# A change to a kernel

A Trainium2 kernel in Tile. Each change is traced through the code before it is run; then its result is given, and at the end why.

## The inputs

From the reference program:

~~~python
D_MODEL = 2048
BATCH = 1
SEQ = 128
DEPTH = 1
DEC_BATCH = 1
DEC_SEQ = 512
PAST_LEN = 128
GRID_W = 64
D_MIX = D_MODEL
D_A = D_MIX // 2
HEAD_A = 64
N_HEADS_A = D_A // HEAD_A
D_B = D_MIX - D_A
N_GROUPS_B = 8
HEAD_B = D_B // N_GROUPS_B
CHUNK = 128
DECAY_LORA = 64
A_LORA = 64
GATE_LORA = 160
C_SHIFT = 3 * D_A + DECAY_LORA + A_LORA + GATE_LORA
P_IN = C_SHIFT + 2 * D_B
D_FF = -(-8 * D_MODEL // (3 * 256)) * 256
RMS_EPS = 1e-6
GN_EPS = HEAD_A * 1e-5
LN_EPS = 1e-5
F32 = jnp.float32
kernel_name = 'hymba_rwkv7_gmlp_flow_step'
_drawn_inputs = setup_inputs
def setup_inputs(seed: int = 0) -> dict:
    key = jax.random.key(seed)
    ks = jax.random.split(key, 32)
    nrm = lambda k, shape, s: jax.random.normal(k, shape, F32) * s
    L = DEPTH
    return {
        'x_prompt': nrm(ks[0], (BATCH, SEQ, D_MODEL), 1.0),
        'x_sample': nrm(ks[1], (DEC_BATCH, DEC_SEQ, D_MODEL), 1.0),
        'state_rwkv': nrm(ks[2], (DEC_BATCH, DEPTH, 2, N_HEADS_A, HEAD_A, HEAD_A), 1.0),
        'c': nrm(ks[3], (DEC_BATCH, D_MODEL), 1.0),
        'c_ctx': nrm(ks[4], (D_MODEL,), 1.0),
        'w_mod': nrm(ks[5], (L, D_MODEL, 6 * D_MODEL), 0.5 * D_MODEL ** -0.5),
        'b_mod': nrm(ks[6], (L, 6 * D_MODEL), 0.02),
        'norm1_g': 1.0 + nrm(ks[7], (L, D_MODEL), 0.05),
        'w_in': nrm(ks[8], (L, D_MODEL, P_IN), D_MODEL ** -0.5),
        'mu_shift': jax.random.uniform(ks[9], (L, 4, C_SHIFT), F32, 0.0, 0.5),
        'w0': jax.random.uniform(ks[10], (L, 2, D_A), F32, -4.0, 1.0),
        'w2': nrm(ks[11], (L, 2, DECAY_LORA, D_A), 0.5 * DECAY_LORA ** -0.5),
        'a0': nrm(ks[12], (L, 2, D_A), 0.5),
        'a2': nrm(ks[13], (L, 2, A_LORA, D_A), 0.5 * A_LORA ** -0.5),
        'g2': nrm(ks[14], (L, GATE_LORA, D_A), GATE_LORA ** -0.5),
        'k_k': 0.85 + nrm(ks[15], (L, D_A), 0.05),
        'k_a': 1.0 + nrm(ks[16], (L, D_A), 0.05),
        'r_k': nrm(ks[17], (L, N_HEADS_A, HEAD_A), 0.1),
        'gn_w': 1.0 + nrm(ks[18], (L, N_HEADS_A, HEAD_A), 0.05),
        'gn_b': nrm(ks[19], (L, N_HEADS_A, HEAD_A), 0.02),
        'gmlp_ln_g': 1.0 + nrm(ks[20], (L, N_GROUPS_B, HEAD_B), 0.05),
        'gmlp_ln_b': nrm(ks[21], (L, N_GROUPS_B, HEAD_B), 0.02),
        'w_spatial': nrm(ks[22], (L, N_GROUPS_B, CHUNK, CHUNK), CHUNK ** -0.5),
        'b_spatial': 1.0 + nrm(ks[23], (L, N_GROUPS_B, CHUNK), 0.05),
        'w_out': nrm(ks[24], (L, D_MIX, D_MODEL), D_MIX ** -0.5),
        'norm2_g': 1.0 + nrm(ks[25], (L, D_MODEL), 0.05),
        'w_ffn_gate': nrm(ks[26], (L, D_MODEL, D_FF), D_MODEL ** -0.5),
        'w_ffn_up': nrm(ks[27], (L, D_MODEL, D_FF), D_MODEL ** -0.5),
        'w_ffn_down': nrm(ks[28], (L, D_FF, D_MODEL), D_FF ** -0.5),
        'final_norm_g': 1.0 + nrm(ks[29], (D_MODEL,), 0.05),
    }
def setup_inputs(seed=0):
    import zlib
    import numpy as np
    out = dict(_drawn_inputs(seed))
    spreads = {}
    factors = {'gn_w': 7.082,
     'gn_b': 21.765,
     'gmlp_ln_g': 7.976,
     'gmlp_ln_b': 31.368,
     'b_spatial': 7.773,
     'norm2_g': 4.023}
    for name, (base, spread) in spreads.items():
        noise = np.random.default_rng([zlib.crc32(name.encode()), seed]).standard_normal(out[name].shape)
        drawn = base * np.exp(spread * noise) if base else spread * noise
        out[name] = __import__('jax').numpy.asarray(drawn.astype(out[name].dtype))
    for name, factor in factors.items():
        out[name] = (out[name] * factor).astype(out[name].dtype)
    return out
~~~

## The kernel

This version passes the check below. Parts that the changes do not touch are left out, as marked.

~~~python
import itertools
import math
from contextlib import ExitStack
import concourse.bass as bass
import concourse.tile as tile
from concourse import mybir
from concourse.masks import make_identity
from concourse._compat import with_exitstack
F32 = mybir.dt.float32
F32R = mybir.dt.float32r
BF16 = mybir.dt.bfloat16
AF = mybir.ActivationFunctionType
# ... lines 13 to 16 left out
P = 128
D = 2048
KB = D // P
T = 640
NT = T // P
HALF = T // 2
# ... lines 23 to 31 left out
DFF = 5632
NFF = DFF // P
# ... lines 34 to 78 left out
F_R, F_G, F_X, F_Z, F_T, REC = 0, 128, 256, 384, 512, 576
# ... lines 80 to 118 left out
    def __init__(self, pool, bufs=1):
        self.pool, self.bufs, self.past = pool, bufs, {}
    def tile(self, shape, dtype, name, tag=None, bufs=None):
        kw = dict(tag=tag) if tag else {}
        t = self.pool.tile(shape, dtype, name=name, **kw, **({"bufs": bufs} if bufs else {}))
        old = self.past.setdefault(tag or name, [])
        old.append(t.tensor.name)
        if len(old) > (bufs or self.bufs):
            PRED[t.tensor.name] = old[-1 - (bufs or self.bufs)]
        return t
# ... lines 129 to 137 left out
        self.pool, self.tag, self.bufs, self.live = pool, tag, bufs, []
# ... lines 139 to 142 left out
    def tile(self, shape, dtype, name):
        assert self.free()
        t = self.pool.tile(shape, dtype, tag=self.tag, name=name, bufs=self.bufs)
        self.live.append([t, False])
        return t
# ... lines 148 to 161 left out
    def tile(self, shape, dtype, name):
        tag = self.idle.pop(0)
        t = self.pool.tile(shape, dtype, tag=tag, name=name)
        self.busy[id(t)] = tag, t
        return t
# ... lines 167 to 172 left out
        self.rest, self.of = rest, {tag: pool for pool, tags in homes for tag in tags.split()}
    def tile(self, shape, dtype, name, tag=None, **kw):
        t = dict(tag=tag) if tag else {}
        return self.of.get(tag or name, self.rest).tile(shape, dtype, name=name, **t, **kw)
# ... lines 177 to 270 left out
def flow_step(ctx: ExitStack, tc, x_prompt, x_sample, state_rwkv, c, c_ctx, w_mod, b_mod,
# ... lines 272 to 285 left out
    dp = ctx.enter_context(tc.tile_pool(name="dram", bufs=1, space=DRAM))
# ... lines 287 to 318 left out
    d_op = dp.tile([NFF // 2, 7, P, HALF], F32, name="d_op")
    d_os = dp.tile([NFF // 2, 3, P, 2, HALF], F32, name="d_os")
# ... lines 321 to 351 left out
    def chain(made):
        for a, b in zip(made, made[1:]):
            tc.add_manual_dep(b.ins, a.ins.name, mybir.DependencyInfo(
                mybir.DependencyClass.NoSync, mybir.DependencyReason.DATA), reason="chain")
# ... lines 356 to 367 left out
    with ExitStack() as ph:
# ... lines 369 to 474 left out
        def products(kbs):
            n, first, last = len(kbs), kbs[0] == 0, kbs[-1] == KB - 1
            for b, col in enumerate(FIRST):
# ... lines 478 to 482 left out
                for hf in range(2):
                    dst = early[b][:, HALF * hf:HALF * hf + HALF]
                    if b in KEEP:
                        if first:
                            kept[b, hf] = pe.tile([P, HALF], F32, tag="kept", name="kept", bufs=4)
                        win(kept[b, hf], kbs, hi, lo, hf, first, last)
                        if last:
                            S.copy(dst, kept[b, hf])
                    else:
                        ps = pe.tile([P, HALF], F32, tag="big", name="big", bufs=2)
                        win(ps, kbs, hi, lo, hf, True, True)
                        if first:
                            S.copy(dst, ps)
                        else:
                            V.tensor_add(dst, ps, dst)
# ... lines 498 to 506 left out
        mods = lambda kbs: itertools.chain(modulation(1, kbs), modulation(0, kbs))
# ... lines 508 to 519 left out
        for before, kbs in zip(SEGS, SEGS[1:]):
# ... lines 521 to 553 left out
    for (dst, a, n) in ((slice(0, 24), C_MU, 24), (slice(24, 26), C_MU2, 2), (slice(26, 27), C_MU3, 1)):
        V.tensor_add(c0c[:, dst], prm[:, a:a + n], prm[:, a + n:a + 2 * n])
        V.tensor_add(c0l[:, dst], prm[:, a + 2 * n:a + 3 * n], prm[:, a + 3 * n:a + 4 * n])
# ... lines 557 to 609 left out
    def shifted(dst, pr, b, n=P):
        dst, pr = dst[:n, :], pr[:n, :]
        for (lo, hi, v) in SEG:
            yield oS.activation(dst[:, lo:hi], pr[:, lo:hi], AF.Copy, scale=(c0c if v else c0l)[:n, b:b + 1])
        def add(o, i, m):
            return oV.scalar_tensor_tensor(out=o, in0=i, scalar=mucol(m, b)[:n, :], in1=o, op0=ALU.mult, op1=ALU.add)
        d3, q3 = v3(dst), v3(pr)
        yield add(d3[:, :, 1:CH], q3[:, :, 0:CH - 1], 0)
        yield add(d3[:, :, 0:CH - 1], q3[:, :, 1:CH], 1)
        yield add(dst[:, 576:577], pr[:, 575:576], 0)
        yield add(dst[:, 575:576], pr[:, 576:577], 1)
        yield add(dst[:, CH:LAT], pr[:, 0:LAT - CH], 2)
        yield add(dst[:, 0:LAT - CH], pr[:, CH:LAT], 3)
# ... lines 623 to 645 left out
    def turned(src, dst, name):
        for (t0, t1) in ((0, 4), (4, 5)):
            yield slots.free
            ps = slots.tile([P, 4, P], F32, name)
            yield [oT.transpose(ps[:, t - t0, :], src[:, t * P:(t + 1) * P], ident) for t in range(t0, t1)]
            yield oS.copy(dst[:, t0:t1, :], ps[:, 0:t1 - t0, :])
# ... lines 652 to 670 left out
    def take_k(pr, p, read):
# ... lines 672 to 678 left out
        sq = bk.tile([P, T], F32, tag="t1", name="sqk", bufs=2)
# ... lines 680 to 687 left out
        rb = bp.tile([P, NT, 2, CH], F32, tag="t2", name="rb", bufs=1)
# ... lines 689 to 698 left out
        for d in range(2):
            rev = (lambda ap: ap[:, :, ::-1]) if d else (lambda ap: ap)
            last = 0 if d else CH - 1
            sg = bk.tile([P, T], F32, tag="t1", name="sg", bufs=2)
            tha = bp.tile([P, T], F32, tag="t3", name="tha", bufs=1)
            for hf in range(2):
                s = slice(HALF * hf, HALF * hf + HALF)
                for h, dst in enumerate((sg, tha)):
# ... lines 707 to 711 left out
                    yield oS.activation(dst[:, s], ps, AF.Tanh, scale=0.5, bias=w0h[:, c:c + 1])
# ... lines 713 to 715 left out
            L = bp.tile([P, T], F32, tag="t2", name="L", bufs=1)
# ... lines 717 to 720 left out
            gam = bk.tile([P, T], F32, tag="t1", name="gam", bufs=2)
# ... lines 722 to 735 left out
            f = fs if d == 0 else bk.tile([P, T], F32, tag="t1", name="f", bufs=2)
# ... lines 737 to 801 left out
    def turned_x(p, d, X):
        for (c0, c1) in ((0, 4), (4, 8), (8, NCH)):
# ... lines 804 to 810 left out
            dst = d_S[p, :, d, c0:c1, F_X:F_X + P]
            yield oQ.dma_start(dst[:, :, 0:CH], XT[:, 0:c1 - c0, 0:CH])
            for h in range(2):
                yield oQ.dma_start(dst[hsl(h), :, CH:P], XT[osl(h), 0:c1 - c0, CH:P])
# ... lines 815 to 877 left out
    def take_gu(uu, g, read):
# ... lines 879 to 883 left out
        for (t0, t1) in ((0, 4), (4, 5)):
            yield slots.free
            ps = slots.tile([P, 4, P], F32, "psp")
            yield [oT.matmul(ps[:, t - t0, :], vt[:, t, :], wspT, start=True, stop=True) for t in range(t0, t1)]
            yield oV.tensor_tensor(out=sp[:, t0:t1, :], in0=ps[:, 0:t1 - t0, :],
                                  in1=bsp.unsqueeze(1).to_broadcast([P, t1 - t0, P]), op=ALU.add)
# ... lines 890 to 1031 left out
    parts, praw, ended = {}, [], {}
# ... lines 1033 to 1049 left out
    def parted():
        for n in range(N0, len(pieces)):
# ... lines 1052 to 1060 left out
            parts[n] = hi, lo
    def wides():
        for n in range(N0, len(pieces)):
            b, q = pieces[n]
            yield lambda: n in parts
            hi, lo = parts.pop(n)
# ... lines 1067 to 1097 left out
    big, slots = Ring(Kept(pb), "big", 3), Slots(Kept(pk), "g", 4)
    with tc.manual_schedule(engines={getattr(mybir.EngineType, e) for e in ("PE", "DVE", "Activation", "Pool", "SP")}):
# ... lines 1100 to 1102 left out
        plan.add(parted(), lambda: 1 if len(parts) < 1 else 6)
# ... lines 1104 to 1123 left out
    xau, xal = (xax.enter_context(tc.tile_pool(name=n, bufs=1, side="right")) for n in ("xau", "xal"))
    class xap:
        @staticmethod
        def tile(shape, dtype, tag, name):
            pool = xau if tag in UPPER else xal
            return pool.tile(shape, dtype, tag=tag, name=name)
    UPPER = [f"x1_{m}" for m in range(6)] + ["rs2"]
    x1T = [xap.tile([P, T], F32, tag=f"x1_{m}", name="x1T") for m in reversed(range(KB))][::-1]
    rsp = xap
# ... lines 1133 to 1164 left out
    def add_out(m, halves, hf=None):
        for (lo, hi, v) in ((0, HALF, 0), (HALF, LAT, 0), (LAT, T, 1)):
            if hf is not None and lo // HALF != hf:
                continue
            dst = x1T[m][:, lo:hi]
            o = HALF * (lo // HALF)
            V.scalar_tensor_tensor(out=dst, in0=halves[lo // HALF][:, lo - o:hi - o], scalar=modc[2][:, m, v:v + 1],
                                   in1=dst, op0=ALU.mult, op1=ALU.add)
    with ExitStack() as ph:
# ... lines 1174 to 1178 left out
        py = ph.enter_context(tc.tile_pool(name="py", bufs=1, space=PSUM))
# ... lines 1180 to 1326 left out
        def finish(p):
# ... lines 1328 to 1377 left out
            for (a, b) in hv:
# ... lines 1379 to 1382 left out
                        TE.matmul(ps[hsl(h), cc - a, :], u.Y[hsl(h), 1, cc, :], I2[hsl(h), :], start=True, stop=True)
                dst = v3(bv)[:, a:b, :]
                V.scalar_tensor_tensor(out=dst, in0=ps, scalar=prm[:, C_GW + p:C_GW + p + 1],
                                       in1=dst, op0=ALU.mult, op1=ALU.add)
            for hf in range(2):
                yield
                s = slice(HALF * hf, HALF * hf + HALF)
                ps = po.tile([P, HALF], F32, tag="g", name="pG2")
                four = ((g2h[:, 0, :], gh), (g2h[:, 0, :], gl), (g2l, gh), (g2h[:, 1, :], gq))
                for i, (l, r) in enumerate(four):
                    TE.matmul(ps, l, r[:, s], start=i == 0, stop=i == 3)
                V.scalar_tensor_tensor(out=bv[:, s], in0=bv[:, s], scalar=gb2[:, p:p + 1],
                                       in1=ps, op0=ALU.add, op1=ALU.mult)
            nc.sync.dma_start(d_o[p], bv)
            dump(f"o{p}", bv)
        def wout_b():
            for q in range(2):
                for kb in range(8 + 4 * q, 12 + 4 * q):
                    o_load(kb)
                    yield 0.1
                for m in range(KB):
                    if q == 0:
                        xc = x1T[m].rearrange("p (t n) -> p t n", n=P)
                        for t0, src in ((0, x_sample[0]), (4, x_prompt[0])):
                            n = src.shape[0] // P
                            load = nc.sync.dma_start(xc[:, t0:t0 + n, :],
                                                     src[:, m * P:(m + 1) * P].rearrange("(q t) c -> t q c", t=P))
                            behind(load, done_m[m - 3, 0] if m >= 4 else ended[len(pieces) - 4 + m].made)
                    for n, c in enumerate(wout(m, q)):
                        if q == 0 and n in (2, 6):
                            t0, t1 = ((0, 4), (4, 5))[n // 4]
                            ps = po.tile([P, 4, P], F32, tag="g", name="pxT")
                            for t in range(t0, t1):
                                TE.transpose(ps[:, t - t0, :], xc[:, t, :], ident)
                            S.copy(xc[:, t0:t1, :], ps[:, 0:t1 - t0, :])
                            yield 0.4
                        yield c
        load_s0(0)
        load_s0(1)
        for _ in range(4):
            load_next()
        m3 = Mixer()
        m3.add(wout_b(), 0.8 + 16 * 7.2)
        m3.run(4.0 + 8.0)
        for _ in range(NREC - 4):
            load_next()
        act, ends, nxt, gate = [], [], 0, gates()
        hops = OFF * (NPAIR - 1) + 26
        for hop in range(hops):
            for x in list(ends):
                if next(x[1], 0) == 0:
                    ends.remove(x)
            if hop >= 10:
                next(gate, None)
            if hop == OFF * nxt and nxt < NPAIR:
                act.append((nxt, recur(nxt)))
                nxt += 1
            for p, gen in sorted(act, key=lambda x: 2 - (hop - OFF * x[0]) % 3):
                if next(gen, None) is None:
                    act.remove((p, gen))
                    ends.append((p, finish(p)))
            m3.run(m3.left / (hops - hop - WTAIL))
        assert not act
        for kb in range(ends[0][0]):
            o_load(kb)
        while ends:
            for x in list(ends):
                if next(x[1], 0) == 0:
                    ends.remove(x)
                    o_load(x[0])
            m3.run(1.2)
        m3.drain()
    cbx.close()
    xcx, xdx, gux = ExitStack(), ExitStack(), ExitStack()
    dh = ctx.enter_context(tc.tile_pool(name="dh", bufs=1))
    gu = gux.enter_context(tc.tile_pool(name="gu", bufs=2))
    xdp = xdx.enter_context(tc.tile_pool(name="xdp", bufs=1))
    X = {}
    t1, t2 = slice(0, HALF), slice(HALF, T)
    PORD = (1, 2, 3, 7, 5, 6, 4)
# ... lines 1463 to 1469 stand in the diff
            x = xap.tile([P, 2, HALF], F32R, tag=SPARE[3 * (m - 4) + (3, 7, 6).index(i)], name="xo")
        else:
            k = m if i in (3, 6, 7) else j
            x = xpool(i, k).tile([P, 2, HALF], F32R, tag=f"xo{i}_{k}", name="xo")
        S.copy(x[:, 0, :], src)
        V.tensor_sub(x[:, 1, :], src, x[:, 0, :].bitcast(F32))
        X[i, j] = x
    rs = rsp.tile([P, T], F32, tag="rs2", name="rs2")
    def first_half(j):
        for kb in (j, j + 8):
            x = x1T[kb]
            G.tensor_tensor(out=x[:, t1], in0=x[:, t1], in1=rs[:, t1], op=ALU.mult)
            V.tensor_scalar(x[:, t1], x[:, t1], modc[4][:, kb, 0:1], modc[3][:, kb, 0:1], op0=ALU.mult, op1=ALU.add)
# ... lines 1483 to 1489 stand in the diff
            for w, k0 in ((w_ffn_gate, 0), (w_ffn_gate, 8), (w_ffn_up, 0), (w_ffn_up, 8)):
                pool, bufs = (gus[0], RAWB) if gus else (st, 3)
                raw = pool.tile([P, 4, P], F32, tag="raw", name="raw", bufs=bufs)
                f, r0 = ORDER[n], (k0 + 4 * q) * P
                nc.sync.dma_start(raw, w[0, r0:r0 + 512, f * P:f * P + P].rearrange("(k p) n -> p k n", p=P))
                PW.append(raw)
                yield
    first = load_plain()
    turn4 = itertools.cycle(range(4))
    def parts(raw, nk=4):
        pool, kw = (gus[-1], dict(bufs=1)) if gus and next(turn4) == 3 else (st, {})
        hi = pool.tile([P, 4, P], F32R, tag="hi", name="hi", **kw)
        lo = pool.tile([P, 4, P], F32R, tag="lo", name="lo", **kw)
        S.copy(hi[:, 0:nk], raw[:, 0:nk])
        V.tensor_sub(lo[:, 0:nk], raw[:, 0:nk], hi[:, 0:nk].bitcast(F32))
        return hi, lo
    with ExitStack() as ph:
        np_ = ph.enter_context(tc.tile_pool(name="np", bufs=2))
        pss = ph.enter_context(tc.tile_pool(name="pss", bufs=1, space=PSUM))
        pb2 = ph.enter_context(tc.tile_pool(name="pb2", bufs=2, space=PSUM))
        ones = np_.tile([P, P], F32, name="ones", bufs=1)
        V.memset(ones, 1.0)
        V.tensor_scalar_add(modc[4], modc[4], 1.0)
        V.tensor_tensor(out=modc[4], in0=modc[4],
                        in1=prm[:, C_N2:C_N2 + KB].unsqueeze(2).to_broadcast([P, KB, 2]), op=ALU.mult)
        ss = [pss.tile([P, HALF], F32, name=f"ss{hf}") for hf in range(2)]
        sqs = []
        def stats():
            hf, m, sq = sqs.pop(0)
            TE.matmul(ss[hf], ones, sq, start=(m == 0), stop=(m == KB - 1))
            if m == KB - 1:
                s = slice(HALF * hf, HALF * hf + HALF)
                V.tensor_scalar(rs[:, s], ss[hf], 1.0 / D, RMS_EPS, op0=ALU.mult, op1=ALU.add)
                S.activation(rs[:, s], rs[:, s], AF.Sqrt)
                V.reciprocal(rs[:, s], rs[:, s])
        def fetched_w():
            for n in range(4 * KB):
                raw = st.tile([P, 4, P], F32, tag="raw", name="raw", bufs=3)
                m, q = divmod(n % (2 * KB), 2)
                nc.sync.dma_start(raw, w_out[0, 4 * q * P:(4 * q + 4) * P, m * P:(m + 1) * P].rearrange("(k p) n -> p k n", p=P))
                pool, kw = (np_, dict(bufs=1)) if n % 4 == 3 else (st, {})
                hi = pool.tile([P, 4, P], F32R, tag="hi", name="hi", **kw)
                lo = pool.tile([P, 4, P], F32R, tag="lo", name="lo", **kw)
                S.copy(hi, raw)
                V.tensor_sub(lo, raw, hi.bitcast(F32))
                yield hi, lo
        pieces_w = fetched_w()
        soon = [next(pieces_w) for _ in range(2)]
        for hf in range(2):
            s = slice(HALF * hf, HALF * hf + HALF)
            for m in range(KB):
                pool = pbig if m % 2 == 0 else pb2
                ps = pool.tile([P, HALF], F32, tag="big", name="big")
                for q in range(2):
                    hi, lo = soon.pop(0)
                    soon.extend(itertools.islice(pieces_w, 1))
                    for k in range(4):
                        kb = 4 * q + k
                        TE.matmul(ps, hi[:, k, :], o_hi[kb][:, s], start=(kb == 0), stop=False)
                        TE.matmul(ps, hi[:, k, :], o_lo[kb][:, s], start=False, stop=False)
                        TE.matmul(ps, lo[:, k, :], o_hi[kb][:, s], start=False, stop=(kb == 7))
                if hf and m == KB - 1:
                    for _ in range(3):
                        next(first)
                if len(sqs) > hf:
                    stats()
                add_out(m, [ps, ps], hf)
                nc.sync.dma_start(d_x1[m][:, s], x1T[m][:, s])
                sq = np_.tile([P, HALF], F32, tag="sq2", name="sq2", bufs=3)
                S.activation(sq, x1T[m][:, s], AF.Square)
                sqs.append((hf, m, sq))
                if hf and m % 2:
                    first_half(m // 2)
        for _ in range(2):
            READY.append(parts(PW.pop(0)))
        while sqs:
            stats()
    obx.close()
    xcp = xcx.enter_context(tc.tile_pool(name="xcp", bufs=1, side="right"))
    def second_half(j):
        for kb, i in ((j, 5), (j + 8, 4)):
            x = x1T[kb]
            V.tensor_tensor(out=x[:, t2], in0=x[:, t2], in1=rs[:, t2], op=ALU.mult)
            for (lo, hi, v) in ((HALF, LAT, 0), (LAT, T, 1)):
                S.activation(x[:, lo:hi], x[:, lo:hi], AF.Identity, scale=modc[4][:, kb, v:v + 1],
                             bias=modc[3][:, kb, v:v + 1])
            operand(i, j, x[:, t2])
    def sums(j):
        a11, a21, a12, a22 = x1T[j][:, t1], x1T[j][:, t2], x1T[j + 8][:, t1], x1T[j + 8][:, t2]
        s3 = gu.tile([P, HALF], F32, tag="s3", name="s3")
        V.tensor_sub(s3, a11, a21)
        operand(7, j, s3)
        V.tensor_add(a21, a21, a22)
        V.tensor_sub(a11, a21, a11)
        operand(6, j, a11)
        V.tensor_sub(a12, a12, a11)
        operand(3, j, a12)
    pP = ctx.enter_context(tc.tile_pool(name="pP", bufs=8, space=PSUM))
    hooks, lag = [], [LAG]
    def tick():
        while len(hooks) > lag[0]:
            hooks.pop(0)()
    def combined(out, a, b, nk=4):
        for o, p, q in zip(out, a, b):
            G.tensor_tensor(out=o[:, 0:nk], in0=p[:, 0:nk], in1=q[:, 0:nk], op=ALU.subtract)
    CP, DONE = {}, {}
    def plain(e):
        n, q, hs = PLAIN[e]
        for u in range(2):
            for b in range(2):
                hi, lo = READY.pop(0)
                next(loads, None)
# ... lines 1602 to 1608 stand in the diff
                    ps, i = CP[n, u, h], ((1, 2), (5, 4))[h][b]
                    for k in range(4):
                        xk = X[i, 4 * q + k]
                        m = DONE.get((n, u, h), 0)
                        DONE[n, u, h] = m + 3
                        TE.matmul(ps, hi[:, k, :], xk[:, 0, :], start=m == 0, stop=False)
                        TE.matmul(ps, hi[:, k, :], xk[:, 1, :], start=False, stop=False)
# ... lines 1616 to 1627 stand in the diff
        for j in range(4, 8):
            second_half(j)
        plain(2)
        plain(3)
        for j in range(4):
            second_half(j)
        for j in JORD[:2]:
            sums(j)
        for n in range(2):
            plain_out(n, 0)
        plain(4)
        plain(5)
        for j in JORD[2:4]:
            sums(j)
        plain(6)
        for j in JORD[4:]:
# ... lines 1644 to 1652 stand in the diff
    def seven(b11, b12, b21, b22, x, hook, nk=4, bank=fresh, last=True, then=()):
        def combine(out, a, b):
            combined(out, a, b, nk)
        t3 = [st.tile([P, 4, P], F32, tag="raw", name="t3", bufs=3) for _ in b11]
        combine(t3, b22, b12)
        combine(b12, b12, b11)
        src = {1: b11, 2: b21, 3: b22, 7: t3, 5: b12, 6: b22, 4: b21}
        order = [raw for i in PORD for raw in src[i]]
        order, ready = order[len(ahead):], ahead[:]
        ahead.clear()
        while len(ready) < 2:
            ready.append(parts(order.pop(0), nk))
        then = list(then)
        for o, i in enumerate(PORD):
            ps, filled = bank(i)
            nq = len(b11)
            for q in range(nq):
                hi, lo = ready.pop(0)
                if order:
                    ready.append(parts(order.pop(0), nk))
                elif then:
                    step = then.pop(0)
                    ahead.append(parts(WD[step], CHK[steps[step[0]][0]]))
                for k in range(nk):
                    xk = x(i, 4 * q + k)
                    f, l = q == 0 and k == 0 and not filled, q == nq - 1 and k == nk - 1 and last
                    TE.matmul(ps, hi[:, k, :], xk[:, 0, :], start=f, stop=False)
                    TE.matmul(ps, hi[:, k, :], xk[:, 1, :], start=False, stop=False)
                    TE.matmul(ps, lo[:, k, :], xk[:, 0, :], start=False, stop=l)
            if i == 3:
                combine(b22, b22, b12)
                combine(b21, b21, b22)
            if last:
                hooks.append(lambda o=o, ps=ps: hook(o, ps))
            tick()
            yield o
    tags = lambda *js: itertools.cycle([f"x1_{j}" for j in js])
    wtags, stags, ctags = tags(13, 2, 11, 10, 4, 3, 12, 5, 14, 15), tags(8, 1, 0, 9), tags(6, 7, 0, 8)
    starts = [sum(CHK[:c]) for c in range(len(CHK))]
    steps = [(c, n) for c in range(len(CHK)) for n in (range(8) if c % 2 == 0 else range(7, -1, -1))]
    WD, XD = {}, {}
    def load_down(s):
        if s < len(steps):
            c, n = steps[s]
            for b, r, m in (("11", 0, 0), ("21", 1, 0), ("22", 1, 1), ("12", 0, 1)):
                raw = xap.tile([P, 4, P], F32, tag=next(wtags), name="rawd")
                r0 = (starts[c] + r * NFF // 2) * P
                nc.sync.dma_start(raw[:, 0:CHK[c], :], w_ffn_down[
                    0, r0:r0 + CHK[c] * P, (2 * n + m) * P:(2 * n + m + 1) * P].rearrange("(k p) n -> p k n", p=P))
                WD[s, b] = raw
                yield
    SPLIT = (3, 5, 4)
    def load_ops(c):
        got = {}
        new = lambda i, k: xpool(i, k).tile([P, 2, HALF], F32R, tag=f"xo{i}_{k}", name="xd")
        def direct(i):
            for k in range(CHK[c]):
                XD[i, k] = x = new(i, k)
                nc.sync.dma_start(x.bitcast(F32), d_os[starts[c] + k, SPLIT.index(i)])
        def load(i):
            for k in range(0, CHK[c], 2):
                n = min(2, CHK[c] - k)
                t = xap.tile([P, 2, HALF], F32, tag=next(stags), name="opd")
                nc.sync.dma_start(t[:, 0:n, :], d_op[starts[c] + k:starts[c] + k + n, i - 1].rearrange("k p t -> p k t"))
                got.setdefault(i, []).append((k, n, t))
        def part(i):
            for k, n, t in got[i]:
                for q in range(n):
                    XD[i, k + q] = x = new(i, k + q)
                    S.copy(x[:, 0, :], t[:, q, :])
                    (G if (k + q) in POOLK else V).tensor_tensor(out=x[:, 1, :], in0=t[:, q, :],
                                                               in1=x[:, 0, :].bitcast(F32), op=ALU.subtract)
        load(1)
        load(2)
        yield
        part(1)
        load(7)
        yield
        part(2)
        direct(3)
        load(6)
        yield
        part(7)
        yield
        direct(5)
        part(6)
        yield
        direct(4)
        yield
    ops = iter(())
    AT, BT = (2, 4, 6), (0, 1)
    WB = {}
    def load_w(n):
        if n < NFF:
            f = ORDER[n]
            for b, w, k0 in (("11", w_ffn_gate, 0), ("21", w_ffn_gate, 8), ("22", w_ffn_up, 8), ("12", w_ffn_up, 0)):
                for q in range(2):
                    raw = gu.tile([P, 4, P], F32, tag="raw", name="raw", bufs=RAWB)
                    r0 = (k0 + 4 * q) * P
# ... lines 1752 to 1758 stand in the diff
    def stores(p):
        a, b = acts
        a11, a21, a12, a22 = a[:, t1], a[:, t2], b[:, t1], b[:, t2]
        s3 = gu.tile([P, HALF], F32, tag="s3", name="s3", bufs=2)
        put = lambda i, src: nc.sync.dma_start(d_op[p, i - 1], src)
        G.tensor_tensor(out=s3, in0=a11, in1=a21, op=ALU.subtract)
        put(7, s3)
        G.tensor_tensor(out=a21, in0=a21, in1=a22, op=ALU.add)
        whole.append((p, 4, a22))
        G.tensor_tensor(out=a11, in0=a21, in1=a11, op=ALU.subtract)
        put(6, a11)
        whole.append((p, 5, a21))
        G.tensor_tensor(out=a12, in0=a12, in1=a11, op=ALU.subtract)
        whole.append((p, 3, a12))
        acts.clear()
    whole = []
    def part(n=1):
        while whole and n:
            n -= 1
            p, i, src = whole.pop(0)
            hi = gu.tile([P, HALF], F32R, tag="sp", name="sp", bufs=3)
            lo = src.bitcast(F32R)
            tc.keep_in_program_order(S.copy(hi, src))
            V.tensor_sub(lo, src, hi.bitcast(F32))
            for k, x in enumerate((hi, lo)):
                nc.sync.dma_start(d_os[p, SPLIT.index(i), :, k], x.bitcast(F32))
    tmp = lambda tag: gu.tile([P, HALF], F32, tag=tag, name=tag, bufs=1)
    class Gate:
        def __init__(self, f):
            self.f, self.ps = f, {}
        def __call__(self, o, p):
            f, ps = self.f, self.ps
            ps[PORD[o]] = p
# ... lines 1792 to 1798 stand in the diff
            elif o == 4:
                self.act = act = (gu.tile([P, T], F32, tag="act3", name="act", bufs=1) if f % 3 == 2 else
                                  xap.tile([P, T], F32, tag=f"x1_{6 + f % 3}", name="act"))
                S.copy(act[:, t2], ps[5])
                V.tensor_add(act[:, t1], ps[3], act[:, t2])
            elif o == 5:
                act = self.act
                self.pq = pq = tmp("pq")
                V.tensor_add(pq, ps[6], self.pa)
                V.tensor_add(act[:, t1], act[:, t1], pq)
                V.tensor_add(pq, ps[7], pq)
                V.tensor_add(act[:, t2], act[:, t2], pq)
            elif o == 6:
                c, act = self.c, self.act
                V.tensor_add(c[:, 1, :], ps[4], self.pq)
                S.activation(c, c, AF.Silu)
                V.tensor_mul(act, act, c.rearrange("p h t -> p (h t)"))
                acts.append(act)
                for i, h in (((1, t1),), ((2, t1),))[f % 2]:
                    nc.sync.dma_start(d_op[f // 2, i - 1], act[:, h])
                if f % 2:
# ... lines 1820 to 1826 stand in the diff
            if o == 2:
                loads = itertools.chain(loads, load_w(f + 2))
            if o > 2:
                next(loads, None)
                next(loads, None)
            if f == NFF - 1:
                if o == 1:
                    ops = load_ops(0)
                    next(ops)
                if o in AT:
                    next(ops)
                if o > 3:
                    next(dloads)
    for _ in range(2):
        next(dloads)
    while hooks:
        hooks.pop(0)()
    part(3)
    xdx.close()
    gux.close()
    dn = ctx.enter_context(tc.tile_pool(name="dn", bufs=1))
    acc = dn.tile([P, 8, 7 * HALF], F32, name="acc")
    sse = dn.tile([P, NT, 8], F32, name="sse")
    slot = lambda n, i: acc[:, n, (i - 1) * HALF:i * HALF]
    def seg(h):
        return ((0, HALF, 0),) if h == 0 else ((0, LAT - HALF, 0), (LAT - HALF, HALF, 1))
    class Sum:
        begun = set()
        def __init__(self, n):
            self.n, self.first = n, n not in Sum.begun
            Sum.begun.add(n)
        def __call__(self, o, p):
            dst = slot(self.n, PORD[o])
            if self.first and o % 2:
                S.copy(dst, p)
            elif self.first:
                V.tensor_copy(dst, p)
            else:
                V.tensor_add(dst, dst, p)
    xqs = {}
    def load_x1(n):
        if n >= 0:
            xqs[n] = [xap.tile([P, T], F32, tag=f"x1_{(1, 9)[m]}", name="x1d") for m in range(2)]
            for m in range(2):
                nc.sync.dma_start(xqs[n][m], d_x1[2 * n + m])
    class Last:
        def __init__(self, n):
            self.n, self.ps = n, {}
        def out(self, m, h):
            for (lo, hi, v) in seg(h):
                s = slice(h * HALF + lo, h * HALF + hi)
                V.scalar_tensor_tensor(out=self.cs[m][:, s], in0=self.cs[m][:, s], scalar=modc[5][:, 2 * self.n + m, v:v + 1],
                                       in1=self.xs[m][:, s], op0=ALU.mult, op1=ALU.add)
        def __call__(self, o, p):
            n, ps = self.n, self.ps
            ps[PORD[o]] = p
            if o == 1:
                self.xs = xqs.pop(n)
                self.cs = [xap.tile([P, T], F32, tag=next(ctags), name="cd") for _ in range(2)]
                self.tp = tp = xap.tile([P, 2, HALF], F32, tag="rs2", name="tp")
                S.copy(tp[:, 0], ps[1])
                V.tensor_add(self.cs[0][:, t1], ps[2], tp[:, 0])
                self.out(0, 0)
            elif o == 4:
                act = self.cs[1]
                S.copy(act[:, t2], ps[5])
                V.tensor_add(act[:, t1], ps[3], act[:, t2])
            elif o == 5:
                act, pa, pq = self.cs[1], self.tp[:, 0], self.tp[:, 1]
                V.tensor_add(pq, ps[6], pa)
                V.tensor_add(act[:, t1], act[:, t1], pq)
                V.tensor_add(pq, ps[7], pq)
                V.tensor_add(act[:, t2], act[:, t2], pq)
                self.out(1, 0)
            elif o == 6:
                nc.sync.dma_start(acc[:, n, 5 * HALF:5 * HALF + 256],
                                  final_norm_g[n * 256:(n + 1) * 256].partition_broadcast(P))
                V.tensor_add(self.cs[0][:, t2], ps[4], self.tp[:, 1])
                later.append((2, lambda: (self.out(1, 1), self.out(0, 1))))
                later.append((ROWO, self.rows))
# ... lines 1907 to 1911 left out
                pr = pP.tile([P, 2, 256], F32, tag="P", name="prd")
# ... lines 1913 to 1932 left out
    held = {}
    for s, (c, n) in enumerate(steps):
        b11, b21, b22, b12 = ([WD.pop((s, b))] for b in ("11", "21", "22", "12"))
        dloads = itertools.chain(dloads, load_down(s + 2))
        final, turn, after = c == NC - 1, s % 8 == 7 and c < NC - 1, s % 8 == 0 and c > 0
# ... lines 1938 to 2016 left out
~~~

## The check

Each version is built for the chip and then run in the instruction-level simulator with its race detector on. The run must end, and the outputs must be finite and agree with the reference within bounds. A version can fail by a data race, a semaphore race, a deadlock, NaN or inf, wrong values, a read of memory that it has not written, or a refusal by the build. The simulator fills memory that was never written with NaN and refuses most reads of bytes that still belong to an earlier tile. Tile gives a tile its slot at its first write; tiles of one tag take their slots in the order in which the code first writes them, while other ready work may be reordered; a deadlock over slots is found when the kernel is built. The race detector takes semaphore waits and drains, with what follows from them, as order. Queue order serves between TensorE's matmuls and transposes, except in the row-tile case below; on another engine it does not order a compute instruction's write after an earlier compute instruction's read, whatever the distance. It also counts as data races, when nothing orders them, two engines on one PSUM bank and 32-partition quadrant, reads included; two matmuls from different row tiles of one tiling mode into one bank and quadrant; and two Pool instructions in which different Q7 cores both read or both write the same 16 partitions, the cores being counted from each operand's start partition. A wait on an engine's compute instruction covers its earlier compute instructions. Most reads of SBUF or PSUM bytes last written under another tensor's name are refused, padding included.

## Change 1, to the kernel above

~~~diff
--- before.py
+++ after.py
@@ -1463,7 +1463,7 @@
     def xpool(i, j):
         return xep if i < 3 and j < 4 else xcp if j < 4 else xdp
     JORD = (6, 7, 0, 1, 2, 3, 4, 5)
-    SPARE = ["rs2"] + [f"x1_{m}" for m in (15, 0, 8, 1, 9, 2, 10, 3, 11, 4, 12)]
+    SPARE = ["rs2"] + [f"x1_{m}" for m in (15, 0, 8, 9, 1, 10, 11, 2, 12, 14, 3)]
     def operand(i, j, src):
         m = JORD.index(j)
         if i in (3, 6, 7) and m >= 4:
@@ -1483,7 +1483,9 @@
         operand(1, j, x1T[j][:, t1])
         operand(2, j, x1T[j + 8][:, t1])
     ORDER = tuple(f for p in range(NFF // 2) for f in (p, p + NFF // 2))
-    PLAIN = ((0, 0, (0,)), (1, 0, (0,)), (0, 1, (0,)), (1, 1, (0, 1)), (0, 1, (1,)), (0, 0, (1,)), (1, 0, (1,)))
+    PLAIN = ((0, 0, (0,)), (1, 0, (0,)), (0, 1, (0,)), (1, 1, (0, 1)), (0, 1, (1,)), (0, 0, (1,)), (1, 0, (1,)),
+             (2, 0, (0, 1)), (2, 1, (0, 1)))
+    NPL = 3
     PW, READY, gus = [], [], [gu, dh]
     def load_plain():
         for n, q, _ in PLAIN:
@@ -1602,7 +1604,7 @@
                 if PW:
                     READY.append(parts(PW.pop(0)))
                 elif len(ahead) < 2:
-                    ahead.append(parts(WB[2, "11", len(ahead)]))
+                    ahead.append(parts(WB[NPL, "11", len(ahead)]))
                 for h in hs:
                     if (n, u, h) not in CP:
                         CP[n, u, h] = pP.tile([P, 512], F32, tag="P", name="C")[:, 0:HALF]
@@ -1616,12 +1618,14 @@
                         TE.matmul(ps, lo[:, k, :], xk[:, 0, :], start=False, stop=m == 45)
     def plain_out(n, h):
         if h == 0:
-            acts.append(xap.tile([P, T], F32, tag=f"x1_{6 + n}", name="act"))
-        pa, dst = tmp("pa"), acts[n][:, (t1, t2)[h]]
+            plains[n] = (xap.tile([P, T], F32, tag=f"x1_{6 + n}", name="act") if n < 2 else
+                         gu.tile([P, T], F32, tag="act3", name="act", bufs=1))
+            acts.append(plains[n])
+        pa, dst = tmp("pa"), plains[n][:, (t1, t2)[h]]
         S.activation(pa, CP[n, 0, h], AF.Silu)
         V.tensor_mul(dst, pa, CP[n, 1, h])
         if h == 0:
-            nc.sync.dma_start(d_op[0, n], dst)
+            nc.sync.dma_start(d_op[n // 2, n % 2], dst)
     def first_blocks():
         plain(0)
         plain(1)
@@ -1644,9 +1648,15 @@
             sums(j)
         for n in range(2):
             plain_out(n, 1)
-        for j in JORD:
+        stores(0)
+        plain(7)
+        for j in range(4):
             operand(5, j, x1T[j][:, t2])
-        stores(0)
+        plain(8)
+        for j in range(4, 8):
+            operand(5, j, x1T[j][:, t2])
+        for h in range(2):
+            plain_out(2, h)
     def fresh(i):
         return pP.tile([P, 512], F32, tag="P", name=f"P{i}")[:, 0:HALF], False
     ahead = []
@@ -1752,7 +1762,8 @@
                     nc.sync.dma_start(raw, w[0, r0:r0 + 512, f * P:f * P + P].rearrange("(k p) n -> p k n", p=P))
                     WB[n, b, q] = raw
                     yield
-    loads = itertools.chain(first, load_w(2), load_w(3))
+    loads = itertools.chain(first, load_w(NPL), load_w(NPL + 1))
+    plains = {}
     for _ in range(9):
         next(loads)
     acts = []
@@ -1792,7 +1803,7 @@
             if o < 3:
                 part()
             if o == 1:
-                self.c = xap.tile([P, 2, HALF], F32, tag=f"x1_{(14, 5)[f % 2]}", name="c")
+                self.c = xap.tile([P, 2, HALF], F32, tag=f"x1_{(13, 5)[f % 2]}", name="c")
                 self.pa = tmp("pa")
                 S.copy(self.pa, ps[1])
                 V.tensor_add(self.c[:, 0, :], ps[2], self.pa)
@@ -1820,7 +1831,7 @@
                     stores(f // 2)
     dloads = itertools.chain(load_down(0), load_down(1))
     first_blocks()
-    for f in range(2, NFF):
+    for f in range(NPL, NFF):
         b = {n: [WB.pop((f, n, q)) for q in range(2)] for n in ("11", "12", "21", "22")}
         bs = b["11"], b["12"], b["21"], b["22"]
         for o in seven(*bs, lambda i, k: X[i, k], Gate(f)):
~~~

### Trace

1. The diff, hunk by hunk.
 - `SPARE`: the same pool tags except that x1_4 goes and x1_14 comes, in a new order. It gives slots to the X tiles for i in 3, 6, 7 and m >= 4.
 - `PLAIN`: two entries, `(2, 0, (0, 1))` and `(2, 1, (0, 1))`; `NPL = 3`.
 - `plain`: the prefetch reads `WB[NPL, ...]`.
 - `plain_out`: the tile goes into `plains[n]`; n = 2 uses `gu` tag act3; the DRAM index becomes `d_op[n // 2, n % 2]`.
 - `first_blocks`: `stores(0)` moves up, then come plain(7), operand 5 for j 0..3, plain(8), operand 5 for j 4..7, and `plain_out(2, h)`.
 - `loads`: starts at block 3; `plains = {}`.
 - `Gate`: c for even f uses x1_13 in place of x1_14.
 - The main loop starts at `NPL`.

2. `SPARE` has 12 entries, and its index is 3*(m-4) + 0..2, so 0..11: in bounds. m = 4 (j = 2) takes rs2, x1_15, x1_0; m = 5 (j = 3) takes x1_8, x1_9, x1_1; m = 6 (j = 4) takes x1_10, x1_11, x1_2; m = 7 (j = 5) takes x1_12, x1_14, x1_3. Does any of them need a tile whose last reader depends on the write itself? x1T[8..12], x1T[14] and x1T[15] end with the `operand(3, ...)` of sums(0), (1), (2), (3), (4), (6) and (7). For m = 6, i = 7 comes first into x1_11, i = 6 into x1_2, i = 3 into x1_10; x1T[10] and x1T[11] end with sums(2) and sums(3). For m = 7, x1_12 is for i = 3 and x1T[12] ends within sums(4). No self-wait there. x1_0 to x1_3 wait for `operand(5, j)`, which is taken up below.

3. `plain_out` with n = 0, 1, 2 stores to `d_op[0,0]`, `d_op[0,1]`, `d_op[1,0]`. Under `ORDER`, blocks 0 and 1 are pair 0, and block 2 is the first of pair 1. The Gate stores `d_op[f // 2, i - 1]` with i = 1 for even f, so index 0 agrees. `stores(0)` clears `acts` before `plain_out(2)` appends, so block 3's Gate finds two entries and calls `stores(1)`. The indices close.

4. Accumulation: each CP group takes 2 q × 2 b × 4 k × 3 = 48 matmuls, with `stop=m == 45` on the last. For n = 2, plain(7) and plain(8) each add 24 to each (u, h), so the count is right.

5. PSUM banks. `pP` has bufs=8 and each CP is `[P, 512]` F32, 2 KiB, one bank; the Trainium skill's PSUM page gives 8 such banks per partition, so no ninth exists. First writes: plain(0) makes (0,0,0), (0,1,0); plain(1) makes (1,0,0), (1,1,0); plain(3) adds (1,0,1), (1,1,1); plain(4) adds (0,0,1), (0,1,1). That is 8, all held. plain(7) makes new ones: at u = 0, b = 0 it needs (2,0,0) for h = 0 and (2,0,1) for h = 1, and at u = 1 two more.
 Question: who frees these? Only the readers in `plain_out`: `S.activation(pa, CP[n, 0, h], AF.Silu)` frees (n,0,h), and `V.tensor_mul(dst, pa, CP[n, 1, h])` frees (n,1,h).

6. What does the first `tensor_mul` wait for? `dst` for n = 0, h = 0 is half of `xap.tile([P, T], F32, tag="x1_6")`, and this is that tile's first write. `xap` pools have bufs=1, so the slot comes only with the release of x1T[6], which needs all accessors of x1T[6]. They include sums(6) and, last, `operand(5, j, x1T[j][:, t2])` with j = 6. In the new code that line stands in `for j in range(4, 8)` after plain(8).

7. That the read stands later in the code than the slot's next writer is not by itself fatal, since ready work may be reordered. In the old code `operand(5, 6)` also stood after `plain_out(0, 0)`. What it waits for decides. It makes a new tile: i = 5 skips the SPARE branch, k = j = 6, `xpool(5, 6)` is `xdp` (bufs=1), tag xo5_6. The slot holds the X[5,6] of second_half(6), which must be released by all its readers.
 - Old readers of that tile: plain(3) (q = 1, h has 1) and plain(4) (q = 1, h = 1). Both run in the first 8 banks, so nothing returns to `plain_out`.
 - New readers: those and plain(8), `(2, 1, (0, 1))`, which with h = 1, b = 0 reads `X[5, 4 + k]`, k = 2 giving X[5,6]. The dictionary still holds the second_half tile then, as `operand(5, 6)` is called later.

8. plain(8) at h = 1 writes CP[2,0,1] and CP[2,1,1]. Can those get banks? From step 5 the first free bank is CP[0,0,0], after the activation of `plain_out(0, 0)`: its `pa` is free, so this runs. One bank comes out and CP[2,0,0] takes it. CP[2,0,1] is the next first write of tag P and needs a second one.
 Candidates (CP[1,1,0] waits along with CP[1,0,0]: its `tensor_mul` in `plain_out(1, 0)` reads the `pa` of that activation):
 - CP[0,1,0] is freed by the `tensor_mul` into x1_6, blocked by step 6.
 - CP[1,0,0] is freed by the activation of `plain_out(1, 0)`, which writes a new `tmp("pa")`. That tag has bufs=1, and its earlier tile is released only by the blocked `tensor_mul`.
 - All h = 1 tiles need later `pa` tiles, in order behind these.
 So no second bank appears.

9. The circle: CP[2,0,1] waits for the `tensor_mul` of `plain_out(0, 0)`; that waits for slot x1_6, hence x1T[6]'s release; that waits for `operand(5, 6)`; that waits for xo5_6, hence plain(8)'s read of the old X[5,6]; that matmul writes CP[2,0,1]. No reordering opens it, since every edge is a data or slot dependency. x1_7 closes the same circle for n = 1 through `operand(5, 7)`.

10. Remaining places. x1_0 to x1_3 for X6 now wait for `operand(5, 0..3)`, hence plain(7), which also stands in the circle. `gu` act3 for n = 2 is next taken at f = 5: no conflict. Gate's c on x1_13 is first used at f = 4; x1T[13] ends in sums(5), and `wtags` starts with x1_13 for dloads, but the final loads come later in code order.

11. Weighing: indices, counts and DRAM slots hold. The slot circle of steps 5 to 9 is certain on every schedule and is met when slots are assigned, before any value is computed. The forecast is a deadlock over PSUM banks and the x1_6 slot.

Verdict before the run: it deadlocks (chance of passing: 6 in 100).

### Result

The version deadlocked.

~~~text
DeadlockException: Deadlock detected!
Tile rawd_33226 (needed by I-33227, InstDMACopy from kernel.py::1710) is waiting for a slot of tag 'x1_4' of pool 'xau' (bufs=1); all of that tag's slots are held by x1T_13924.
Tile pa_20970 (needed by I-20971, InstActivation from kernel.py::1625) is waiting for a slot of tag 'pa' (without tag= or offset=, a tile's tag is its name) of pool 'gu' (bufs=1); all of that tag's slots are held by pa_20965.
Tile act_20964 (needed by I-20967, InstTensorTensor from kernel.py::1626) is waiting for a slot of tag 'x1_6' of pool 'xal' (bufs=1); all of that tag's slots are held by x1T_13922.
Tile xo_21413 (needed by I-21414, InstTensorCopy from kernel.py::1474) is waiting for a slot of tag 'xo5_0' of pool 'xcp' (bufs=1); all of that tag's slots are held by xo_20891.
Tile xo_21416 (needed by I-21417, InstTensorCopy from kernel.py::1474) is waiting for a slot of tag 'xo5_1' of pool 'xcp' (bufs=1); all of that tag's slots are held by xo_20903.
Tile xo_21551 (needed by I-21552, InstTensorCopy from kernel.py::1474) is waiting for a slot of tag 'xo5_6' of pool 'xdp' (bufs=1); all of that tag's slots are held by xo_20673.
Tile xo_21554 (needed by I-21555, InstTensorCopy from kernel.py::1474) is waiting for a slot of tag 'xo5_7' of pool 'xdp' (bufs=1); all of that tag's slots are held by xo_20685.
Tile rawd_33477 (needed by I-33478, InstDMACopy from kernel.py::1710) is waiting for a slot of tag 'x1_15' of pool 'xal' (bufs=1); all of that tag's slots are held by xo_21222.
Tile xo_21419 (needed by I-21420, InstTensorCopy from kernel.py::1474) is waiting for a slot of tag 'xo5_2' of pool 'xcp' (bufs=1); all of that tag's slots are held by xo_20915.
Tile xo_21227 (needed by I-21228, InstTensorCopy from kernel.py::1474) is waiting for a slot of tag 'x1_0' of pool 'xau' (bufs=1); all of that tag's slots are held by x1T_13928.
[cut]
~~~

## Trying a fix

Steps 5 to 9 found it: act_20964 waits for x1_6 behind x1T_13922, pa_20970 behind pa_20965, xo_21551 for xo5_6; the list is cut. plain(7) needs four banks before `operand(5, 6)`, so both early act tiles need slots independent of it: act3 and x1_13.

~~~diff
--- before.py
+++ after.py
@@ -1619,5 +1619,5 @@
     def plain_out(n, h):
         if h == 0:
-            plains[n] = (xap.tile([P, T], F32, tag=f"x1_{6 + n}", name="act") if n < 2 else
+            plains[n] = (xap.tile([P, T], F32, tag=f"x1_{(13, 7)[n - 1]}", name="act") if n else
                          gu.tile([P, T], F32, tag="act3", name="act", bufs=1))
             acts.append(plains[n])
~~~

Block 0 takes act3 at once, block 1 takes x1_13 after sums(5), which needs no PSUM, so four banks return before plain(7). Block 2 takes x1_7 after `operand(5, 7)`. Its last `part` is at f = 4, o = 2, before x1_7 is rewritten at o = 4; c takes x1_13 at f = 4 and act3 returns at f = 5. No space is added. The risk is a later slot circle that the first hid, likely in left-out lines. Chance of passing: 82 in 100.

The patched version passed the check.

The run confirms that the build now finishes and the check holds; the patched version was not run on a chip. The patch cures the fault and keeps block 2 among the plain blocks. Two statements made before the run need correcting. Not all of sums(5) is free of PSUM: its `operand(6, j, a11)` goes into x1_3, which waits for `operand(5, 3)` and so for plain(7). The release of x1T[13] needs only the operations that read or write that tile, the last being `operand(3, j, a12)`, and these do not wait for x1_3. The last `part` on block 2's tile is at f = 4, o = 1; the one at o = 2 is on block 3's tile. The conclusion about x1_7 stands. No run tested only some of the three tag changes, so the run alone does not show that each is needed.

## Why change 1 failed

The rule that decides: with one slot per tag, the next tile gets it only after the held tile's last reader has run. It comes from the code and the message.

Before the change, the readers of the old X[5,6] were plain(3) and plain(4). Both wrote within the first eight PSUM slots, so operand 5 needed no slot back from `plain_out`.

On a chip. The build stops while the instructions are being ordered, so no program exists and nothing reaches a chip.

The trace in hindsight. The forecast of the trace was right. Steps 5 to 9 decided it, and they hold; step 9 closes the circle. Recounted: eight CP tiles before plain(7), 48 matmuls per group, twelve `SPARE` entries with indices 0 to 11.

The message settles that the first activation did get `pa` and that the second waits for it. It also confirms step 10 on `x1_0`: `xo_21227` waits for it behind `x1T_13928`, which is x1T[0], the first tile of that tag. The PSUM link is not in the printed part of the message and rests on the count in the code. The patched version bears it out: only the slots of the three act tiles changed, and the build finished.

To carry over. When a change adds matmul groups to a pool whose slots are all held, follow the evacuation that frees the next slot: check that its output tile does not need the release of a tile whose last reader waits for the added matmuls.
